# A change to a kernel

A Trainium2 kernel in raw Bass. Each change is traced through the code before it is run; then its result is given, and at the end why.

## The inputs

From the reference program:

~~~python
D_MODEL = 1024
BATCH = 1
SEQ = 512
DEPTH = 2
CHUNK = 64
HEAD_DIM = 64
NORM_EPS = 1e-6
D_RWKV = D_MODEL // 2
N_RWKV_HEADS = D_RWKV // HEAD_DIM
D_CONV = D_MODEL // 2
CONV_WIDTH = 31
LORA_DECAY = 64
LORA_ICLR = 64
LORA_GATE = 128
GN_EPS = 1e-5 * HEAD_DIM
CONV_LN_EPS = 1e-5
COLS_RWKV = 3 * D_RWKV + LORA_DECAY + LORA_ICLR + LORA_GATE
COLS_A = COLS_RWKV + 2 * D_CONV
N_FOX_HEADS = D_MODEL // HEAD_DIM
D_FOX = N_FOX_HEADS * HEAD_DIM
COLS_C = 4 * D_FOX + N_FOX_HEADS
Q_BLOCK = 128
D_FF = 2816
N_A_LAYERS = (DEPTH + 1) // 2
N_C_LAYERS = DEPTH // 2
GRID_W = 64
ROPE_THETA = 10000.0
EPS = 1e-6
MLA_HEADS = 6
MLA_NOPE = 64
MLA_ROPE = 32
MLA_V = 64
MLA_Q_RANK = 256
MLA_KV_RANK = 128
GQA_HEADS = 6
GQA_KV_HEADS = 2
GQA_DIM = 64
GMLP_GROUPS = 4
GMLP_DIM = 64
GMLP_CHUNK = 128
W_A = MLA_HEADS * MLA_V
W_B = GQA_HEADS * GQA_DIM
W_C = GMLP_GROUPS * GMLP_DIM
D_MIX = W_A + W_B + W_C
D_IN = 1568
MEM_TOKENS = 256
MEM_HEADS = 4
MEM_DIM = 128
CONV_W = 3
def setup_inputs(seed=0):
    out = dict(first_inputs(seed))
    for name, value in second_inputs(seed + 1).items():
        if name != "x":
            out[name + "_2"] = value
    return out
def setup_inputs(seed=0):
    import zlib
    import numpy as np
    out = dict(_drawn_inputs(seed))
    spreads = {}
    factors = {'a_lnx_g': 5.072,
     'c_q_norm_g': 7.198,
     'c_k_norm_g': 7.938,
     'mla_q_norm_2': 8.0,
     'gqa_q_norm_2': 8.0,
     'gqa_k_norm_2': 8.0,
     'gmlp_v_norm_2': 5.163,
     'gmlp_b_s_2': 5.412,
     'mem_x_norm_2': 8.0,
     'mem_kv_norm_2': 8.0,
     'ffn_conv_b_2': 8.0}
    for name, (base, spread) in spreads.items():
        noise = np.random.default_rng([zlib.crc32(name.encode()), seed]).standard_normal(out[name].shape)
        drawn = base * np.exp(spread * noise) if base else spread * noise
        out[name] = __import__('jax').numpy.asarray(drawn.astype(out[name].dtype))
    for name, factor in factors.items():
        out[name] = (out[name] * factor).astype(out[name].dtype)
    return out
~~~

## The kernel

This version passes the check below. Parts that the changes do not touch are left out, as marked.

~~~python
from contextlib import ExitStack
import numpy as np
import concourse.bass as bass
from concourse import mybir
ALU = mybir.AluOpType
ACT = mybir.ActivationFunctionType
AX = mybir.AxisListType
F32 = mybir.dt.float32
F32R = mybir.dt.float32r
P128 = 128
T = 512
TT = T // P128
D = 1024
DT = D // P128
FF = 2816
FT = FF // P128
HD = 64
# ... lines 18 to 21 left out
CONVW = 31
# ... lines 23 to 55 left out
def build(nc, dram, out, phases, final=True):
    ctx = ExitStack()
    with ctx:
# ... lines 59 to 66 left out
        H = sb("H", [128, DT, T])
        SC = sb("SC", [128, DT, T])
        HID = sb("HID", [128, FT, T])
# ... lines 70 to 72 left out
        WK = sb("WK", [128, 38, T])
        RS = sb("RS", [128, 2, T])
        VEC = sb("VEC", [128, NVEC])
        VH = sb("VH", [128, 96])
        OMU = sb("OMU", [128, 18])
        CON = sb("CON", [128, NCON])
        ST = sb("ST", [128, 3, 64])
        AS = sb("AS", [128, 4, 8])
        NRM = sb("NRM", [128, 2, TT])
        PST = sb("PST", [128, 2, TT])
        PS = ctx.enter_context(nc.psum_tensor("PS", [128, 8, 512], F32))
# ... lines 84 to 87 left out
        def S(name):
            if name not in sems:
                sems[name] = ctx.enter_context(nc.semaphore(name))
            return sems[name]
        def vec(name, i, n=1):
            o = VEC_OFF[name]
            return VEC[:, o + i:o + i + n] if isinstance(i, int) else VEC[:, bass.ds(i + o, n)]
        def con(name):
            return CON[:, CON_OFF[name]:CON_OFF[name] + dict(CON_SPEC)[name]]
        ident, ones, blk = con("ident"), con("ones"), con("blk")
# ... lines 98 to 102 left out
        for kind, idx in phases:
# ... lines 104 to 166 left out
                pe.wait_ge(S("panel_out"), p.P - 1)
        def bank(slot, i=0):
            return PS[:, 4 * slot + i, :]
        def feature_hi(pe, p, s_, hi, ks, first, i=0, n=T, fresh=None):
# ... lines 171 to 186 stand in the diff
            feature_hi(pe, p, s_, hi, ks, first, i, n, fresh)
            feature_lo(pe, p, s_, lo, ks, last, i, n, fresh)
        def two_tiles(pe, p):
            pe_bank(pe, p)
            for i in range(2):
                feature_piece(pe, p, i, h_hi, h_lo, range(DT), True, True, i)
        def first_tiles(pe, p, n, tiles):
            pe_bank(pe, p)
            pe.wait_ge(S("w_lo"), p.N + tiles)
            for k in range(DT):
                w = slice(128 * k, 128 * k + 128)
# ... lines 198 to 203 left out
            for i in range(tiles):
                feature_lo(pe, p, i, h_lo, range(DT), True, i, fresh=h_fresh(n))
                if i == 0:
                    norm_spread(pe, p, n)
        def first_tokens(pe, p, n, pieces, cols):
            pe_bank(pe, p)
            def part(s_, last_part):
# ... lines 211 to 240 left out
        def token_piece(pe, p, s_, hi, lo, ks, cols, first, last, tiles=TT):
# ... lines 242 to 265 left out
        def norm_square(act, pos, k):
            wait_x(act, pos, k)
            if pos < len(plan):
                gain = input_gain(*plan[pos][:2])
                nc.scalar.activation(WK_R[:, XHI + k, :], X[:, k, :], ACT.Copy, scale=gain(k)).then_inc(S("norm_hi"), 1)
            nc.scalar.activation(SC[:, k, :], X[:, k, :], ACT.Square).then_inc(S("norm_squares"), 1)
# ... lines 272 to 298 left out
        def running(dve, name, at, squares, sq_at, d):
            if 0 < d < DT - 1:
                dve.wait_ge(S(squares), sq_at + d + 1)
                if d > 1:
                    dve.wait_ge(S(name), at + d - 1)
                nc.vector.tensor_tensor(SC[:, 0, :], SC[:, 0, :], SC[:, d, :], ALU.add).then_inc(S(name), 1)
        def early(pos):
            return pos > 0 and plan[pos - 1][0] in ("mixb", "mem", "ffnc")
        def norm_act(act, pos, n, P0):
# ... lines 308 to 314 left out
            nc.scalar.activation(NRM[:, 0, :], PS[:, 4 * (1 - P0 % 2) + 3, 0:T:128], ACT.Sqrt, bias=eps[:, 0:1], scale=1.0 / D).then_inc(S("norm_root"), 1)
# ... lines 316 to 321 left out
        def norm_recip(dve, n):
            dve.wait_ge(S("norm_root"), n + 1)
            nc.vector.reciprocal(NRM[:, 1, :], NRM[:, 0, :]).then_inc(S("norm_recip"), 1)
# ... lines 325 to 337 left out
        def h_hi_t(k, t):
            return WK_R[:, XHI + k, 128 * t:128 * t + 128]
        def h_lo_t(k, t):
# ... lines 341 to 346 stand in the diff
            P0, N0, _, per = where
            return Panel(P0 + d, N0 + d * per, d, P0 + d, N0 + d * per, (N0 + d * per) // 2)
        def out_product(pe, kind, p, hi, lo, fresh, between=None):
            pe_bank(pe, p)
            ks = out_pieces(kind)
            for s_, k in enumerate(ks):
                f = fresh if p.is_first() else None
                feature_hi(pe, p, s_, hi, k, s_ == 0, fresh=f)
                if between and s_ == len(ks) - 1:
                    between()
                feature_lo(pe, p, s_, lo, k, s_ == len(ks) - 1, fresh=f)
        def out_done(eng, p, kind):
            eng.wait_ge(S("piece_done"), p.N + len(out_pieces(kind)))
        def post_pe(pe, kind, where, m, hi, lo, fresh):
            last = out_panel(where, DT - 1)
            sums = 4 * last.slot + 1
            def early_sums():
                pe.wait_ge(S("post_running"), (DT - 2) * (m + 1))
                token_sums(pe, sums, 0, True, False)
            for d in range(DT):
                out_product(pe, kind, out_panel(where, d), hi, lo, fresh, early_sums if d == DT - 1 else None)
            pe.wait_ge(S("post_squares"), DT * (m + 1))
            token_sums(pe, sums, DT - 1, False, True).then_inc(S("post_sum"), 1)
# ... lines 370 to 373 left out
        def want_sqrt(act, n):
            if n > 0:
                act.wait_ge(S("table_wanted"), n)
            nc.scalar.activation(eps[:, 4:5], eps[:, 1:2], ACT.Sqrt).then_inc(S("table_wanted"), 1)
        def post_act(act, kind, where, m, pos, gain):
            n = len(out_pieces(kind))
            for d in range(DT):
# ... lines 381 to 386 left out
                nc.scalar.activation(SC[:, d, :], bank(p.slot), ACT.Square).then_inc(S("post_squares"), 1)
                if d < DT - 1:
                    nc.scalar.activation(F[:, d, :], bank(p.slot), ACT.Copy, scale=gain(d)).then_inc(S("panel_out"), 1)
                ahead(split_hi, act, p, n - 1)
            act.wait_ge(S("post_sum"), m + 1)
            nc.scalar.activation(PST[:, 0, :], PS[:, 4 * p.slot + 1, 0:T:128], ACT.Sqrt, bias=eps[:, 0:1], scale=1.0 / D).then_inc(S("post_root"), 1)
            nc.scalar.activation(F[:, DT - 1, :], bank(p.slot), ACT.Copy, scale=gain(DT - 1)).then_inc(S("panel_out"), 1)
        def post_dve(dve, kind, where, m):
# ... lines 395 to 403 left out
            nc.vector.reciprocal(PST[:, 1, :], PST[:, 0, :]).then_inc(S("post_recip"), 1)
            ahead(split_lo, dve, p, last)
            dve.wait_ge(S("post_spread"), m + 1)
            def add(k):
                dve.wait_ge(S("post_scaled"), DT * m + k + 1)
                nc.vector.tensor_tensor(X[:, k, :], X[:, k, :], F[:, k, :], ALU.add).then_inc(S("x_post"), 1)
# ... lines 410 to 415 left out
        def res_pe(pe, kind, where, hi, lo, fresh):
            for d in range(DT):
                out_product(pe, kind, out_panel(where, d), hi, lo, fresh)
# ... lines 419 to 433 left out
        def res_dve(dve, kind, where, after):
            for d in range(DT):
                p, last = out_panel(where, d), len(out_pieces(kind)) - 1
                for s_ in range(last):
                    ahead(split_lo, dve, p, s_)
                out_done(dve, p, kind)
                nc.vector.tensor_tensor(X[:, d, :], X[:, d, :], bank(p.slot), ALU.add).then_inc(S("panel_out"), 1)
# ... lines 441 to 453 stand in the diff
            load_pieces(sp, group(b, "ffn", 1), lambda e, s_: dram["ffn_dn"][idx, e, :, PIECE * s_:min(PIECE * s_ + PIECE, FT * 128)])
        def ffn_pe(pe, n, b):
            g = group(b, "ffn", 0)
# ... lines 457 to 496 left out
        eps = sb("eps", [128, 5])
        cones = CON[:, CON_OFF["ones"]:CON_OFF["ones"] + 1].to_broadcast([128, T])
        mods = {}
        env = dict(nc=nc, S=S, X=X, H=H, SC=SC, HID=HID, WK=WK, WK_R=WK_R, SC_R=SC_R, H_LO=H_LO, HID_LO=HID_LO, XHI=XHI, RS=RS, VEC=VEC, VH=VH, OMU=OMU,
# ... lines 501 to 505 left out
                   parts_act=parts_act, parts_dve=parts_dve, sb=sb, cones=cones, token_spread=token_spread,
                   out_panel=out_panel, out_product=out_product)
        for kind, maker in makers().items():
# ... lines 509 to 516 left out
        def _(sp):
            sp.dma_start(VEC[:], dram["vec"]).then_inc(S("vec_loaded"), 16)
# ... lines 519 to 538 left out
        def _(pool):
            for i, v in enumerate((EPS, 1.0, GN_EPS, LN_EPS)):
                nc.gpsimd.memset(eps[:, i:i + 1], v).then_inc(S("eps_set"), 1)
# ... lines 542 to 564 left out
        def _(dve):
            dve.wait_ge(S("vec_loaded"), 16)
            nc.vector.tensor_scalar(VH[:], vec("ng", 0, 96), 0.5, None, ALU.mult).then_inc(S("half_gains"), 1)
            nc.vector.tensor_scalar(OMU[:, 0:14], vec("mu", 0, 14), -1.0, 1.0, ALU.mult, ALU.add).then_inc(S("one_minus"), 1)
            nc.vector.tensor_scalar(OMU[:, 14:18], vec("k_a", 0, 4), -1.0, 1.0, ALU.mult, ALU.add).then_inc(S("one_minus"), 1)
# ... lines 570 to 593 left out
        def _(pe):
            pe.wait_ge(S("const_loaded"), 16)
            for pos, (kind, idx, n, b) in enumerate(plan):
# ... lines 597 to 605 left out
                hi0 = mods[kind]["hi0"]
                hi, lo = lambda k: WK_R[:, hi0 + k, :], lambda k: H_LO[:, k, :]
                fresh = "mix_hi", "mix_lo", b["mix"]
# ... lines 609 to 624 left out
        self.slot = P0 % 2
# ... lines 626 to 631 left out
class Steps:
    def __init__(self, eng, sem, at=0):
# ... lines 634 to 637 left out
    def done(self, *instructions):
        for i in instructions:
            self.sig(i)
        self.eng.wait_ge(self.sem, self.n)
def attention(env, spec):
    S, PS, AS, nc, ident = env["S"], env["PS"], env["AS"], env["nc"], env["ident"]
# ... lines 644 to 715 left out
def pair_attention(env, spec):
    S, PS, AS, nc, ident = env["S"], env["PS"], env["AS"], env["nc"], env["ident"]
# ... lines 718 to 829 left out
def turning(env, name, nf, src, rows=None, banks=(7, 3)):
    S, PS, ident = env["S"], env["PS"], env["ident"]
# ... lines 832 to 845 left out
def make_ffnc(env):
    S, PS, HID, SC, H, vec, nc = (env[k] for k in ("S", "PS", "HID", "SC", "H", "vec", "nc"))
    bank, panels = env["bank"], env["panels"]
# ... lines 849 to 861 left out
    def act(act, idx, n, b):
        WK_R = env["WK_R"]
        def one(p, first=False, last=False):
            e = p.e
            for part in range(2):
# ... lines 867 to 874 left out
                nc.scalar.activation(SC[:, 4 * p.slot + part, :], SC[:, 4 * p.slot + 2 + part, :], ACT.Identity,
                                     bias=vec("fcb", idx * 2 * FT + part * FT + e),
                                     scale=vec("fcw", (idx * 3 + 1) * 2 * FT + part * FT + e)).then_inc(S("centre_tap"), 1)
# ... lines 878 to 917 left out
def make_mem(env):
    S, PS, SC, WK, H, vec, nc, flat = (env[k] for k in ("S", "PS", "SC", "WK", "H", "vec", "nc", "flat"))
    bank, ones, eps = env["bank"], env["ones"], env["eps"]
# ... lines 921 to 928 left out
    HI0 = 0
# ... lines 930 to 1040 left out
def make_mixc(env):
    S, PS, SC, HID, WK, H, ST, vec, nc, flat = (env[k] for k in ("S", "PS", "SC", "HID", "WK", "H", "ST", "vec", "nc", "flat"))
    bank, eps, con = env["bank"], env["eps"], env["con"]
# ... lines 1044 to 1050 left out
    HI0 = 8
# ... lines 1052 to 1058 left out
        both = [(2 * g + i, slice(HD * i, HD * i + HD), 32 * i + 2 * g + i) for i in range(2)]
# ... lines 1060 to 1124 left out
    def act(act, idx, n, b):
# ... lines 1126 to 1153 left out
        st = Steps(act, S("fox_act"))
        act.wait_ge(S("panel_out"), P + 13)
        st.done(nc.scalar.activation(tmp, logf, ACT.Abs))
        st.done(nc.scalar.activation(tmp, tmp, ACT.Exp, scale=-1.0))
        st.sig(nc.scalar.activation(tmp, tmp, ACT.Ln, bias=eps[:, 1:2]))
        def placed(fs):
            for f in fs:
                act.wait_ge(S("fox_turned"), f + 1)
                o, scale = (k_hi(f), vec("ckg", 0)) if f < DT else (q_hi[:, f - DT, :], qg)
# ... lines 1163 to 1183 left out
    def dve(dve, idx, n, b):
        st = Steps(dve, S("fox_dve"))
        st.done(nc.vector.tensor_scalar(qg, vec("cqg", 0), HD ** -0.5, None, ALU.mult))
        g = env["group"](b, "mixc", 0)
        tt, stt = nc.vector.tensor_tensor, nc.vector.scalar_tensor_tensor
# ... lines 1189 to 1191 left out
        def sums(i):
# ... lines 1193 to 1215 left out
        def low(fs):
            for f in fs:
                dve.wait_ge(S("fox_hi"), f + 1)
                o, hi, scale = (k_lo[:, f, :], k_hi(f), vec("ckg", 0)) if f < DT else (q_lo[:, f - DT, :], q_hi[:, f - DT, :], qg)
# ... lines 1220 to 1249 left out
def make_mixb(env):
    S, PS, SC, HID, WK, H, RS, vec, nc, flat = (env[k] for k in ("S", "PS", "SC", "HID", "WK", "H", "RS", "vec", "nc", "flat"))
    WK_R, HID_LO, H_LO = env["WK_R"], env["HID_LO"], env["H_LO"]
    eps, con, ones, ident = env["eps"], env["con"], env["ones"], env["ident"]
    tt, ts, stt = nc.vector.tensor_tensor, nc.vector.tensor_scalar, nc.vector.scalar_tensor_tensor
    HI0 = 10
# ... lines 1256 to 1485 left out
    def act(act, idx, n, b):
# ... lines 1487 to 1539 left out
        st = Steps(act, S("hyb_act"), 2 * n)
# ... lines 1541 to 1551 left out
        for f in range(16):
# ... lines 1553 to 1556 left out
            if f == 14:
                act.wait_ge(S("gmlp_sum"), n + 1)
                nc.scalar.activation(MST[:, 1, 0:4], PS[:, A + 2, 0:T:128], ACT.Sqrt, bias=eps[:, 0:1],
                                     scale=1.0 / 256).then_inc(S("gmlp_root"), 1)
            act.wait_ge(S("heads_turned"), 16 * n + f + 1)
            copy(head_hi(f), PS[0:head_rows(f), head_bank(b, f), :], head_scale(f)).then_inc(S("heads_hi"), 1)
        def squared(g):
            act.wait_ge(*((S("at_out"), b["unit"] + TT * (g + 1)) if g < NG - 1 else (S("at_pv"), b["unit"] + TT * NG)))
            nc.scalar.activation(SQO[:, g, :], PS[:, 6 + g % 2, :], ACT.Square).then_inc(S("hyb_o_squares"), 1)
        def beside(u):
            if u == 3:
                act.wait_ge(S("gmlp_normed"), 2 * (n + 1))
                for k in (6, 7):
                    copy(WK_R[:, HI0 + k, :], H[:, k, :]).then_inc(S("mix_hi"), 1)
        att["act"](act, b["unit"], squared, beside)
        act.wait_ge(S("hyb_o_sums"), n + 1)
        nc.scalar.activation(MST[:, 1, 44:52].rearrange("p (i t) -> p i t", i=2), PS[:, 2:4, 0:T:128], ACT.Sqrt, bias=eps[:, 0:1],
                             scale=1.0 / 384).then_inc(S("hyb_o_root"), 1)
        for j in range(6):
            act.wait_ge(S("hyb_o_placed"), 6 * n + j + 1)
            copy(WK_R[:, HI0 + ORDER[2 + j], :], H[:, ORDER[2 + j], :]).then_inc(S("mix_hi"), 1)
    def dve(dve, idx, n, b):
        A, B = halves(b)
        st = Steps(dve, S("hyb_dve"), STEPS * n)
# ... lines 1581 to 1657 left out
        for f in range(16):
            if f == 6:
                for gp in range(2):
                    dve.wait_ge(S("spatial"), 2 * n + gp + 1)
                    stt(out=mixed[gp].rearrange("p (t c) -> p t c", t=TT), in0=PS[:, A + gp, :].rearrange("p (t c) -> p t c", t=TT),
                        scalar=vec("vn", 2 * idx + gp), in1=bs[:, gp, :].unsqueeze(1).to_broadcast([128, TT, 128]),
                        op0=ALU.mult, op1=ALU.add).then_inc(S("mixed_scaled"), 1)
                dve.wait_ge(S("mixed_scaled"), 2 * (n + 1))
                dve.wait_ge(S("hyb_act"), 2 * (n + 1))
                for gp in range(2):
                    tt(U[:, gp, :], U[:, gp, :], mixed[gp], ALU.mult).then_inc(S("gmlp_y"), 1)
# ... lines 1669 to 1673 left out
        nc.vector.reciprocal(MST[:, 0, 0:4], MST[:, 1, 0:4]).then_inc(S("gmlp_recip"), 1)
        def beside(u):
# ... lines 1676 to 1681 left out
            if u == 4:
                for j, k in enumerate((6, 7)):
                    dve.wait_ge(S("mix_hi"), b["mix"] + j + 1)
                    tt(H_LO[:, k, :], H[:, k, :], WK_R[:, HI0 + k, :].bitcast(F32), ALU.subtract).then_inc(S("mix_lo"), 1)
# ... lines 1686 to 1690 left out
        nc.vector.reciprocal(MST[:, 0, 44:52], MST[:, 1, 44:52]).then_inc(S("hyb_o_recip"), 1)
        dve.wait_ge(S("at_out"), b["unit"] + att["n"])
        for j in range(7):
# ... lines 1694 to 1698 left out
            if j >= 1:
                k = ORDER[1 + j]
                dve.wait_ge(S("mix_hi"), b["mix"] + j + 2)
                tt(H_LO[:, k, :], H[:, k, :], WK_R[:, HI0 + k, :].bitcast(F32), ALU.subtract).then_inc(S("mix_lo"), 1)
    return dict(sp=sp, pool=pool, pe=pe, act=act, dve=dve, hi0=HI0, out_pe=out_pe)
def make_mixa(env):
    S, PS, SC, HID, WK, H, RS, ST, vec, nc, flat = (env[k] for k in ("S", "PS", "SC", "HID", "WK", "H", "RS", "ST", "vec", "nc", "flat"))
    eps, con, ones, blk, ident, bank, OMU = (env[k] for k in ("eps", "con", "ones", "blk", "ident", "bank", "OMU"))
# ... lines 1707 to 1710 left out
    PAD = CONVW - 1
    glu = flat(WK, 0, 4 * (T + PAD)).rearrange("p (f t) -> p f t", f=4)
    acc, csq = WK[:, 5:9, :], WK[:, 0:4, :]
    sg, cum, A_, G_ = WK[:, 9:13, :], WK[:, 13:17, :], WK[:, 17:21, :], WK[:, 21:25, :]
    updn, gup, kkn = SC[:, 2, :], SC[:, 3, :], WK[:, 25:29, :]
    e_in, e_inv, bonus = acc, cum, cum
# ... lines 1717 to 1719 left out
    sums, recips = ST[:, 0, 0:32], ST[:, 1, 0:32]
    Vt, At, Bt, Kt = WK[:, 30:34, :], H[:, 0:4, :], WK[:, 34:38, :], H[:, 4:8, :]
# ... lines 1722 to 1724 left out
    NV, Z, W = WK[:, 25:29, :], WK[:, 17:21, :], SC[:, 4:8, :]
    state4 = lambda r, a, n: flat(r, a, 256 * n).rearrange("p (c h v) -> p c h v", c=n, h=NHP)
    E2 = [state4(H, 0, 8), state4(SC, 0, 8)]
    F2 = [state4(WK, 9, 8), state4(HID, 4, 8)]
    S2 = [state4(WK, 25, 8), state4(HID, 18, 6)]
    steps = [flat(RS, 0, 256).rearrange("p (h v) -> p h v", h=NHP), RS[:, 0, 256:512].rearrange("p (h v) -> p h v", h=NHP)]
    y = WK[:, 34:38, :]
# ... lines 1732 to 1737 stand in the diff
        return 16 * (h % 2) + 4 * q + h // 2
    def panel(b, i):
        P0, N0, _, _ = env["group"](b, "mixa", 0)
        return Panel(P0 + i, N0 + i, i, P0 + i, N0 + i, (N0 + i) // 2)
    def sp(sp, idx, n, b):
        load, group = env["load_pieces"], env["group"]
        for i, e in enumerate(ORDER):
# ... lines 1745 to 1747 left out
        load(sp, group(b, "mixa", 1), lambda e, s_: env["dram"]["a_out"][e])
    def pool(pool, idx, n, b):
        pool.wait_ge(S("norm_sum"), b["norm"] + 1)
        pool.dma_start(SC[:, 2:4, :], env["dram"]["a_lora"].rearrange("p (a c) -> p a c", a=2)).then_inc(S("lora_loaded"), 16)
        nc.gpsimd.memset(glu[:, :, 0:PAD], 0.0).then_inc(S("pool_set"), 1)
        pool.wait_ge(S("glu_made"), 4)
# ... lines 1754 to 1759 stand in the diff
            f, o = k % 4, PS[:, LORA[k % 2], :]
            c = slice(128 * f, 128 * f + 128)
            if k >= 2:
                pe.wait_ge(S("lora_copied"), k - 1)
            if k < 8:
                rows = slice(64 * (k // 4), 64 * (k // 4) + 64)
# ... lines 1766 to 1769 left out
        def head_sums(f, o, src, sem):
            for t in range(TT):
                mm = pe.matmul(PS[:, o, 128 * t:128 * t + 128], src[:, f, 128 * t:128 * t + 128], blk, start=(t == 0), stop=(t == TT - 1))
            mm.then_inc(S(sem), 1)
        def head_spread(f, o, sem):
            for t in range(TT):
                for par in range(2):
                    i = 8 * f + 2 * t + par
                    mm = pe.matmul(PS[64 * par:64 * par + 64, o, 128 * t:128 * t + 128], recips[:, i:i + 1].to_broadcast([128, 64]), ident,
                                   start=True, stop=True)
            mm.then_inc(S(sem), 1)
# ... lines 1781 to 1797 left out
        for i in range(22):
# ... lines 1799 to 1804 left out
            if i == 5:
                for f in range(4):
                    pe.wait_ge(S("head_squares"), f + 1)
# ... lines 1808 to 1811 left out
            if i == 8:
                pe.wait_ge(S("head_recips"), 1)
# ... lines 1814 to 1820 left out
            if i == 16:
                pe.wait_ge(S("factors_made"), 12)
                gram(0, (3, 5))
            if i == 19:
                pe.wait_ge(S("lora_copied"), 12)
                for f in range(4):
                    pe.wait_ge(S("factors_made"), 16 + f + 1)
                    pe.matmul(PS[:, BB[f], :], blk, SC[:, 4 + f, :], start=True, stop=True).then_inc(S("kk_sums"), 1)
        pe.wait_ge(S("panel_out"), P + 22)
        pe.wait_ge(S("factors_made"), 28)
        gram(1, (0, 4))
        pe.wait_ge(S("mats_masked"), 2)
        pe.wait_ge(S("factors_made"), 32)
# ... lines 1834 to 1837 left out
        pe.wait_ge(S("factors_made"), 36)
# ... lines 1839 to 1878 left out
        outer(0, BB, [(W, Bt)]).then_inc(S("ef_done"), 1)
        pe.wait_ge(S("wy_copied"), 12)
        outer(0, BA, [(Kt, Vt), (Bt, Z)]).then_inc(S("ef_done"), 1)
        pe.wait_ge(S("ef_copied"), 4)
        outer(1, BB, [(W, Bt)]).then_inc(S("ef_done"), 1)
        pe.wait_ge(S("ef_copied"), 8)
        outer(1, BA, [(Kt, Vt), (Bt, Z)]).then_inc(S("ef_done"), 1)
        rounds = [0]
        def tokens(banks, l, r_, first, last):
            for x in range(4):
                if rounds[0]:
                    pe.wait_ge(S("round_done"), rounds[0])
                for q in range(TT):
                    for par in range(2):
                        for j in range(4):
                            hp = (x + j) % 4
                            h, r, o = 2 * hp + par, slice(C * j, C * j + C), 128 * q + C * j
# ... lines 1896 to 1900 left out
        tokens(BB, W, Qt, True, True)
        pe.wait_ge(S("ef_copied"), 16)
        pe.wait_ge(S("factors_made"), 40)
        tokens(BB, Vt, Gt, True, False)
        tokens(BB, Z, Qt, False, False)
        for c in range(1, NCH):
            ts = slice(C * c, C * c + C)
            if c > 1:
                pe.wait_ge(S("state_ready"), 2 * (c - 1))
            if c < NCH - 1:
                for hp in range(NHP):
                    for par in range(2):
                        rows = slice(64 * par, 64 * par + 64)
                        mm = pe.matmul(PS[rows, BA[2 * (c % 2) + par], 64 * hp:64 * hp + 64], F2[c // 8][rows, c % 8, hp, :], state(c)[rows, hp, :],
                                       start=True, stop=True)
                mm.then_inc(S("fs_done"), 1)
            for par, hp in ((0, 0), (1, 1), (0, 2), (1, 3), (1, 0), (0, 1), (1, 2), (0, 3)):
# ... lines 1918 to 1946 stand in the diff
        def lora(k):
            f = k % 4
            act.wait_ge(S("lora_done"), k + 1)
            src = PS[:, LORA[k % 2], :]
            if k < 8:
                o = sc.activation((sg, A_)[k // 4][:, f, :], src, ACT.Sigmoid, bias=vec(("dbase", "ibase")[k // 4], f))
            else:
                o = sc.activation(G_[:, f, :], src, ACT.Copy)
            o.then_inc(S("lora_copied"), 1)
        shifts = 0
        for i, e in enumerate(ORDER):
# ... lines 1958 to 1961 left out
            if 1 <= i < 5:
                act.wait_ge(S("panel_out"), P + i)
                sc.activation(SC[:, 3 + i, :], K_[:, i - 1, :], ACT.Square, scale=vec("k_k", i - 1)).then_inc(S("head_squares"), 1)
            if i == 5:
                act.wait_ge(S("panel_out"), P + 5)
                sc.activation(lora_in[0:64, :], lora_in[0:64, :], ACT.Tanh).then_inc(S("lora_act"), 1)
            if i == 6:
                act.wait_ge(S("panel_out"), P + 6)
                sc.activation(gate_in, gate_in, ACT.Sigmoid).then_inc(S("lora_act"), 1)
                act.wait_ge(S("kk_floor"), 4)
                sc.activation(sums, sums, ACT.Sqrt).then_inc(S("head_roots"), 1)
            if 7 <= i < 11:
                act.wait_ge(S("panel_out"), P + i)
                sc.activation(cgate[:, i - 7, :], cgate[:, i - 7, :], ACT.Sigmoid).then_inc(S("cgate_made"), 1)
            if i in (11, 12):
                for f in (2 * i - 22, 2 * i - 21):
                    act.wait_ge(S("decay_sums"), 2 * f + 2)
                    sc.activation(e_in[:, f, :], cum[:, f, :], ACT.Exp, scale=-DECAY).then_inc(S("decays"), 1)
                    sc.activation(e_inv[:, f, :], cum[:, f, :], ACT.Exp, scale=DECAY).then_inc(S("decays"), 1)
                    sc.activation(sg[:, f, :], sg[:, f, :], ACT.Exp, scale=-DECAY).then_inc(S("decays"), 1)
            if i == 13:
                act.wait_ge(S("decays"), 12)
                sc.activation(ends, e_in[:, :, C - 1:T:C], ACT.Copy).then_inc(S("decays"), 1)
            if e < 14:
                act.wait_ge(S("proj_scaled"), shifts + 1)
                sc.activation(HID[:, e, :], SC[:, p.slot, :], ACT.Copy, scale=OMU[:, e:e + 1]).then_inc(S("shift_base"), 1)
# ... lines 1988 to 1991 left out
        for f in range(16):
            act.wait_ge(S("rwkv_turned"), f + 1)
            sc.activation((Vt, At, Bt, Kt)[f // 4][:, f % 4, :], PS[:, (3, 5)[f % 2], :], ACT.Copy,
                          scale=-1.0 if f // 4 == 2 else 1.0).then_inc(S("rwkv_placed"), 1)
        for k, (dst, banks) in enumerate(((NV, BA), (W, BB), (Z, BA))):
            act.wait_ge(S("wy_done"), k + 1)
            for q in range(TT):
                sc.activation(dst[:, q, :], PS[:, banks[q], :], ACT.Copy).then_inc(S("wy_copied"), 1)
        for half in range(2):
            for k, (dst, banks) in enumerate(((F2, BB), (E2, BA))):
                act.wait_ge(S("ef_done"), 2 * half + k + 1)
                for j in range(4):
                    o = dst[half].rearrange("p c h v -> p c (h v)")[:, j:8:4, :]
                    sc.activation(o, PS[:, banks[j], :].rearrange("p (c v) -> p c v", c=2), ACT.Copy).then_inc(S("ef_copied"), 1)
        act.wait_ge(S("y_done"), 1)
# ... lines 2007 to 2029 stand in the diff
        tt, stt = ve.tensor_tensor, ve.scalar_tensor_tensor
        st = Steps(dve, S("rwkv_dve"))
        def decay(f):
            dve.wait_ge(S("lora_copied"), f + 1)
            ve.tensor_tensor_scan(cum[:, f, :], con("reset"), sg[:, f, :], 0.0, ALU.mult, ALU.add).then_inc(S("decay_sums"), 1)
            dve.wait_ge(S("decay_sums"), 2 * f + 1)
            tt(sg[:, f, :], cum[:, f, :], sg[:, f, :], ALU.subtract).then_inc(S("decay_sums"), 1)
        def kk_floor():
            for f in range(4):
                dve.wait_ge(S("kk_sums"), f + 1)
                ve.tensor_scalar(sums[:, 8 * f:8 * f + 8], PS[:, KKB[f], 0:T:64], 1e-24, None, ALU.max).then_inc(S("kk_floor"), 1)
        def kk_recip():
            dve.wait_ge(S("head_roots"), 1)
            ve.reciprocal(recips, sums).then_inc(S("head_recips"), 1)
        def kk_made():
            dve.wait_ge(S("panel_out"), P + 4)
            for f in range(4):
                dve.wait_ge(S("kk_sums"), 4 + f + 1)
                stt(out=kkn[:, f, :], in0=K_[:, f, :], scalar=vec("k_k", f), in1=PS[:, KKB[f], :], op0=ALU.mult, op1=ALU.mult).then_inc(S("factors_made"), 1)
        def glu_made(f):
# ... lines 2050 to 2053 left out
            tt(glu[:, f, PAD:PAD + T], cval[:, f, :], cgate[:, f, :], ALU.mult).then_inc(S("glu_made"), 1)
        def k_made(fs):
# ... lines 2056 to 2059 left out
            dve.wait_ge(S("factors_made"), 4)
# ... lines 2061 to 2068 left out
        def beta_made():
            for f in range(4):
                tt(beta[:, f, :], kkn[:, f, :], A_[:, f, :], ALU.mult).then_inc(S("factors_made"), 1)
            dve.wait_ge(S("factors_made"), 12)
        def alpha_made():
            for f in range(4):
                tt(alpha[:, f, :], kkn[:, f, :], sg[:, f, :], ALU.mult).then_inc(S("factors_made"), 1)
        def chunks(x, f):
            return x[:, f, :].rearrange("p (c t) -> p c t", t=C)
        def at_ends(dst, src):
            dve.wait_ge(S("decays"), 13)
            for f in range(4):
                tt(chunks(dst, f), chunks(src, f), ends[:, f, :].unsqueeze(2).to_broadcast([128, NCH, C]), ALU.mult).then_inc(S("factors_made"), 1)
        def rk_made():
            dve.wait_ge(S("panel_out"), P + 18)
            for f in range(4):
                stt(out=SC[:, 4 + f, :], in0=R_[:, f, :], scalar=vec("r_k", f), in1=K_[:, f, :], op0=ALU.mult, op1=ALU.mult).then_inc(S("factors_made"), 1)
        def rho_made():
            for f in range(4):
                tt(rho[:, f, :], R_[:, f, :], e_in[:, f, :], ALU.mult).then_inc(S("factors_made"), 1)
        def kappa_made():
            for f in range(4):
                tt(kappa[:, f, :], K_[:, f, :], e_inv[:, f, :], ALU.mult).then_inc(S("factors_made"), 1)
        def kappa_end_made():
            dve.wait_ge(S("kk_sums"), 12)
            dve.wait_ge(S("factors_made"), 28)
            at_ends(kappa_end, kappa)
        def masked(kind, banks, dst, m):
            for par in range(2):
# ... lines 2098 to 2104 stand in the diff
                j, f = taps[done[0]]
                src, w = glu[:, f, j:j + T], vec("cw", 4 * j + f)
                if j == 0:
# ... lines 2108 to 2114 stand in the diff
        extras = {6: [kk_floor], 7: [kk_recip], 8: [], 9: [kk_made, lambda: decay(0)], 10: [lambda: decay(1), lambda: decay(2)],
                  11: [lambda: decay(3), lambda: glu_made(0)], 12: [lambda: k_made((0, 1)), lambda: glu_made(1)],
                  13: [lambda: k_made((2, 3)), lambda: glu_made(2)], 14: [a_scaled, lambda: glu_made(3)], 15: [alpha_made, beta_made],
                  16: [lambda: at_ends(beta_end, beta)], 17: [lambda: masked(0, (3, 5), M_, "mlow")],
                  18: [rk_made], 19: [rho_made], 20: [kappa_made], 21: [kappa_end_made]}
        shifts = 0
        for i, e in enumerate(ORDER):
# ... lines 2122 to 2126 left out
            if e < 14:
                tt(SC[:, p.slot, :], bank(p.slot), RS[:, 1, :], ALU.mult).then_inc(S("proj_scaled"), 1)
            else:
                tt(HID[:, e, :], bank(p.slot), RS[:, 1, :], ALU.mult).then_inc(S("panel_out"), 1)
            for job in extras.get(i, ()):
                job()
            if e < 14:
                dve.wait_ge(S("shift_base"), shifts + 1)
                stt(out=HID[:, e, 1:T], in0=SC[:, p.slot, 0:T - 1], scalar=vec("mu", e), in1=HID[:, e, 1:T],
                    op0=ALU.mult, op1=ALU.add).then_inc(S("panel_out"), 1)
                shifts += 1
        dve.wait_ge(S("panel_out"), P + 22)
        for f in range(4):
            dve.wait_ge(S("kk_sums"), 8 + f + 1)
            tt(bonus[:, f, :], V_[:, f, :], PS[:, BB[f], :], ALU.mult).then_inc(S("factors_made"), 1)
        masked(1, (0, 4), Nt, "mup")
        dve.wait_ge(S("mats_masked"), 2)
        st.done(ve.transpose(Mp, M_.rearrange("p h s -> p s h")))
        dve.wait_ge(S("pool_set"), 3)
        for s in range(C - 1):
            m, a = C - 1 - s, s + 1
            o = prod[:, 0:m * a].rearrange("p (t a) -> p t a", t=m)
            st.done(tt(o, Mp[:, s, a:C].unsqueeze(2).to_broadcast([128, m, a]), Tp[:, s, 0:a].unsqueeze(1).to_broadcast([128, m, a]), ALU.mult))
            st.done(tt(Tp[:, a:C, 0:a], Tp[:, a:C, 0:a], o, ALU.add))
# ... lines 2151 to 2161 stand in the diff
                dve.wait_ge(S("state_ready"), 2 * (c - 1))
            d = steps[c % 2]
            st.done(tt(d, state(c), ends[:, :, c:c + 1].to_broadcast([128, NHP, 64]), ALU.mult))
            st.done(tt(d, d, E2[c // 8][:, c % 8], ALU.add))
            conv(1)
            dve.wait_ge(S("fs_done"), c)
            for par in range(2):
# ... lines 2169 to 2196 stand in the diff
def _cols(a):
    a = np.asarray(a)
    a = a.reshape(-1, 128)
    return a.T
# ... lines 2201 to 2206 left out
def _constants():
# ... lines 2208 to 2210 left out
    rows = np.repeat(np.arange(T // 64, dtype=np.float32), 64)
    colm = np.tile(np.arange(64, dtype=np.float32), T // 64)
# ... lines 2213 to 2298 left out
~~~

## The check

Each version is built for the chip and then run in the instruction-level simulator with its race detector on. The run must end, and the outputs must be finite and agree with the reference within bounds. A version can fail by a data race, a semaphore race, a deadlock, NaN or inf, wrong values, a read of memory that it has not written, or a refusal by the build. The simulator fills memory that was never written with NaN and refuses most reads of bytes that still belong to an earlier tile. The race detector takes semaphore waits and drains, with what follows from them, as order. Queue order serves between TensorE's matmuls and transposes, except in the row-tile case below; on another engine it does not order a compute instruction's write after an earlier compute instruction's read, whatever the distance. It also counts as data races, when nothing orders them, two engines on one PSUM bank and 32-partition quadrant, reads included; two matmuls from different row tiles of one tiling mode into one bank and quadrant; and two Pool instructions in which different Q7 cores both read or both write the same 16 partitions, the cores being counted from each operand's start partition. A wait on an engine's compute instruction covers its earlier compute instructions. Most reads of SBUF or PSUM bytes last written under another tensor's name are refused, padding included.

## Change 1, to the kernel above

~~~diff
--- before.py
+++ after.py
@@ -171,16 +171,16 @@
             slot = p.nslot(s_)
             pe.wait_ge(S("w_lo"), p.N + (s_ + 1))
             for b_, k in enumerate(ks):
-                w, o = slice(128 * b_, 128 * b_ + 128), PS[:, 4 * p.slot + i, 0:n]
+                w, o = slice(128 * (k % 8), 128 * (k % 8) + 128), PS[:, 4 * p.slot + i, 0:n]
                 if fresh:
-                    pe.wait_ge(S(fresh[0]), fresh[2] + k + 1)
+                    pe.wait_ge(S(fresh[0]), fresh[2] + min(ks) + b_ + 1)
                 pe.matmul(o, WHI[:, slot, w], hi(k), start=(first and b_ == 0), stop=False)
                 pe.matmul(o, WLO[:, slot, w], hi(k), start=False, stop=False)
         def feature_lo(pe, p, s_, lo, ks, last, i=0, n=T, fresh=None):
             for b_, k in enumerate(ks):
-                w, o = slice(128 * b_, 128 * b_ + 128), PS[:, 4 * p.slot + i, 0:n]
+                w, o = slice(128 * (k % 8), 128 * (k % 8) + 128), PS[:, 4 * p.slot + i, 0:n]
                 if fresh:
-                    pe.wait_ge(S(fresh[1]), fresh[2] + k + 1)
+                    pe.wait_ge(S(fresh[1]), fresh[2] + min(ks) + b_ + 1)
                 mm = pe.matmul(o, WHI[:, p.nslot(s_), w], lo(k), start=False, stop=(last and b_ == len(ks) - 1))
             mm.then_inc(S("piece_done"), 1)
         def feature_piece(pe, p, s_, hi, lo, ks, first, last, i=0, n=T, fresh=None):
@@ -341,6 +341,8 @@
             return H_LO[:, k, 128 * t:128 * t + 128]
         F = WK
         def out_pieces(kind):
+            if kind == "mixa":
+                return [[4, 5, 6, 7, 0, 1, 2, 3]]
             nk = {"ffn": FT, "ffnc": FT, "mem": 4}.get(kind, DT)
             return [list(range(k, min(k + 8, nk))) for k in range(0, nk, 8)]
         def out_panel(where, d):
@@ -441,13 +443,13 @@
                 if after:
                     running(dve, "norm_running", (DT - 2) * early_before[after[0]], "norm_squares", DT * after[1], d - 1)
                 ahead(split_lo, dve, p, last)
-        def parts_act(act, made, at, n, hi0):
-            for k in range(n):
+        def parts_act(act, made, at, n, hi0, order=None):
+            for k in order or range(n):
                 made(act, k)
                 nc.scalar.activation(WK_R[:, hi0 + k, :], H[:, k, :], ACT.Copy).then_inc(S("mix_hi"), 1)
-        def parts_dve(dve, at, n, hi0):
-            for k in range(n):
-                dve.wait_ge(S("mix_hi"), at + k + 1)
+        def parts_dve(dve, at, n, hi0, order=None):
+            for j, k in enumerate(order or range(n)):
+                dve.wait_ge(S("mix_hi"), at + j + 1)
                 nc.vector.tensor_tensor(H_LO[:, k, :], H[:, k, :], WK_R[:, hi0 + k, :].bitcast(F32), ALU.subtract).then_inc(S("mix_lo"), 1)
         def ffn_sp(sp, idx, b):
             load_pieces(sp, group(b, "ffn", 0), lambda e, s_: dram["ffn_gu"][idx, e, :, PIECE * s_:PIECE * s_ + PIECE])
@@ -1732,6 +1734,9 @@
     HI0 = 25
     BA, BB = [0, 4, 3, 5], [6, 7, 1, 2]
     KKB, LORA = [1, 2, 3, 5], [6, 7]
+    OUT_ORDER = (4, 5, 6, 7, 0, 1, 2, 3)
+    OWN = 3
+    SPREAD = [BA[1], BA[2], BA[3], BB[3]]
     def state(c):
         return E2[0][:, 0] if c == 1 else S2[0][:, c - 2] if c < 10 else S2[1][:, c - 10]
     def hc(h, q):
@@ -1754,6 +1759,16 @@
         nc.gpsimd.memset(Tp, 0.0).then_inc(S("pool_set"), 1)
         pool.wait_ge(S("pool_set"), 2)
         nc.gpsimd.memset(flat(HID, 16, 1024)[:, 0:1024:C + 1], 1.0).then_inc(S("pool_set"), 1)
+        pool.wait_ge(S("factors_made"), 24)
+        part, o = WK[:, 29, :], acc[:, OWN, :]
+        for j in range(CONVW):
+            w = vec("cw", 4 * j + OWN).to_broadcast([128, T])
+            if j > 0:
+                pool.wait_ge(S("conv_pool"), 2 * j)
+            nc.gpsimd.tensor_tensor(part, glu[:, OWN, j:j + T], w, ALU.mult).then_inc(S("conv_pool"), 1)
+            pool.wait_ge(S("conv_pool"), 2 * j + 1)
+            before = vec("cb", OWN).to_broadcast([128, T]) if j == 0 else o
+            nc.gpsimd.tensor_tensor(o, part, before, ALU.add).then_inc(S("conv_pool"), 1)
     def pe(pe, idx, n, b):
         P = b["P"]
         def lora(k):
@@ -1918,29 +1933,30 @@
                 rows = slice(64 * par, 64 * par + 64)
                 mm = pe.matmul(PS[rows, BB[hp], ts], state(c)[rows, hp, :], rho[rows, hp, ts], start=False, stop=(c == NCH - 1))
         mm.then_inc(S("y_done"), 1)
+        pe.wait_ge(S("conv_tap"), 3 * CONVW)
+        pe.wait_ge(S("conv_pool"), 2 * CONVW)
+        for f in range(4):
+            mm = pe.matmul(PS[:, BA[0], :], ones, acc[:, f, :], start=(f == 0), stop=(f == 3))
+        mm.then_inc(S("ln_sums"), 1)
         for f in range(4):
             pe.wait_ge(S("y_copied"), f + 1)
-            pe.matmul(PS[:, BA[f], :], blk, y[:, f, :], start=True, stop=True).then_inc(S("gn_sums"), 1)
+            pe.matmul(PS[:, BB[f], :], blk, y[:, f, :], start=True, stop=True).then_inc(S("gn_sums"), 1)
+        for f in range(4):
+            pe.wait_ge(S("ln_squares"), f + 1)
+            for t in range(TT):
+                mm = pe.matmul(PS[:, BA[0], 128 * t:128 * t + 128], csq[:, f, 128 * t:128 * t + 128], ones, start=(f == 0 and t == 0),
+                               stop=(f == 3 and t == TT - 1))
+        mm.then_inc(S("ln_sums"), 1)
         for f in range(4):
             pe.wait_ge(S("head_squares"), 4 + f + 1)
             head_sums(f, BB[f], SC[:, 4:8, :], "gn_sums")
+        pe.wait_ge(S("ln_recip"), 1)
+        for t in range(TT):
+            mm = pe.matmul(PS[:, BA[0], 128 * t:128 * t + 128], recips[:, t:t + 1].to_broadcast([128, 128]), ident, start=True, stop=True)
+        mm.then_inc(S("ln_sums"), 1)
         pe.wait_ge(S("head_recips"), 2)
         for f in range(4):
-            head_spread(f, BA[f], "gn_sums")
-        pe.wait_ge(S("conv_tap"), 4 * CONVW)
-        for f in range(4):
-            mm = pe.matmul(PS[:, BB[0], :], ones, acc[:, f, :], start=(f == 0), stop=(f == 3))
-        mm.then_inc(S("gn_sums"), 1)
-        for f in range(4):
-            pe.wait_ge(S("head_squares"), 8 + f + 1)
-            for t in range(TT):
-                mm = pe.matmul(PS[:, BB[1], 128 * t:128 * t + 128], csq[:, f, 128 * t:128 * t + 128], ones, start=(f == 0 and t == 0),
-                               stop=(f == 3 and t == TT - 1))
-        mm.then_inc(S("gn_sums"), 1)
-        pe.wait_ge(S("head_recips"), 3)
-        for t in range(TT):
-            mm = pe.matmul(PS[:, BB[2], 128 * t:128 * t + 128], recips[:, t:t + 1].to_broadcast([128, 128]), ident, start=True, stop=True)
-        mm.then_inc(S("gn_sums"), 1)
+            head_spread(f, SPREAD[f], "gn_sums")
     def act(act, idx, n, b):
         P = b["P"]
         sc = nc.scalar
@@ -2007,23 +2023,23 @@
         for f in range(4):
             sc.activation(y[:, f, :], PS[:, BB[f], :], ACT.Copy).then_inc(S("y_copied"), 1)
         for f in range(4):
+            act.wait_ge(S("ln_centred"), f + 1)
+            sc.activation(csq[:, f, :], acc[:, f, :], ACT.Square).then_inc(S("ln_squares"), 1)
+        for f in range(4):
             act.wait_ge(S("centred"), f + 1)
             sc.activation(SC[:, 4 + f, :], y[:, f, :], ACT.Square).then_inc(S("head_squares"), 1)
+        act.wait_ge(S("ln_sums"), 2)
+        sc.activation(sums[:, 0:TT], PS[:, BA[0], 0:T:128], ACT.Sqrt, bias=eps[:, 3:4], scale=1.0 / 512).then_inc(S("ln_root"), 1)
+        act.wait_ge(S("ln_recip"), 1)
         for f in range(4):
             act.wait_ge(S("gn_sums"), 4 + f + 1)
             sc.activation(sums[:, 8 * f:8 * f + 8], PS[:, BB[f], 0:T:64], ACT.Sqrt, bias=eps[:, 2:3], scale=1.0 / HD).then_inc(S("head_roots"), 1)
-        for f in range(4):
-            act.wait_ge(S("centred"), 4 + f + 1)
-            sc.activation(csq[:, f, :], acc[:, f, :], ACT.Square).then_inc(S("head_squares"), 1)
-        act.wait_ge(S("gn_sums"), 14)
-        act.wait_ge(S("gn_sums"), 12)
-        sc.activation(sums[:, 0:TT], PS[:, BB[1], 0:T:128], ACT.Sqrt, bias=eps[:, 3:4], scale=1.0 / 512).then_inc(S("head_roots"), 1)
         for f in range(4):
             act.wait_ge(S("ln_normed"), f + 1)
             sc.activation(H[:, 4 + f, :], acc[:, f, :], ACT.Silu, scale=vec("cln_g", f), bias=vec("cln_b", f)).then_inc(S("conv_out"), 1)
         def made(act, k):
             act.wait_ge(*((S("rwkv_out"), k + 1) if k < 4 else (S("conv_out"), k - 3)))
-        env["parts_act"](act, made, b["mix"], DT, HI0)
+        env["parts_act"](act, made, b["mix"], DT, HI0, OUT_ORDER)
     def dve(dve, idx, n, b):
         P = b["P"]
         ve = nc.vector
@@ -2098,7 +2114,7 @@
                 dve.wait_ge(S("mats_done"), 2 * kind + par + 1)
                 tt(dst[:, 16 * par:16 * par + 16, :], PS[:, banks[par], :].rearrange("p (h s) -> p h s", h=16),
                    con(m).unsqueeze(1).to_broadcast([128, 16, C]), ALU.mult).then_inc(S("mats_masked"), 1)
-        taps = [(j, f) for j in range(CONVW) for f in range(4)]
+        taps = [(j, f) for j in range(CONVW) for f in range(OWN)]
         done = [0]
         def conv(count):
             for _ in range(min(count, len(taps) - done[0])):
@@ -2108,7 +2124,7 @@
                     dve.wait_ge(S("glu_made"), 4)
                     i = ve.tensor_scalar(acc[:, f, :], src, w, vec("cb", f), ALU.mult, ALU.add)
                 else:
-                    dve.wait_ge(S("conv_tap"), done[0] - 3)
+                    dve.wait_ge(S("conv_tap"), done[0] - 2)
                     i = stt(out=acc[:, f, :], in0=src, scalar=w, in1=acc[:, f, :], op0=ALU.mult, op1=ALU.add)
                 i.then_inc(S("conv_tap"), 1)
                 done[0] += 1
@@ -2151,11 +2167,11 @@
         ve.transpose(Tt.rearrange("p h t -> p t h"), Tp).then_inc(S("inverse"), 1)
         masked(2, (6, 7), Gt, "mupi")
         masked(3, (1, 2), Qt, "mupin")
-        conv(68)
+        conv(62)
         for f in range(4):
             dve.wait_ge(S("round_done"), 4)
             tt(rho[:, f, :], rho[:, f, :], PS[:, BB[f], :], ALU.add).then_inc(S("factors_made"), 1)
-        conv(20)
+        conv(22)
         dve.wait_ge(S("ef_copied"), 16)
         for c in range(1, NCH - 1):
             if c > 1:
@@ -2169,28 +2185,28 @@
                 rows = slice(64 * par, 64 * par + 64)
                 f_s = PS[rows, BA[2 * (c % 2) + par], 0:256].rearrange("p (h v) -> p h v", h=NHP)
                 tt(state(c + 1)[rows], d[rows], f_s, ALU.add).then_inc(S("state_ready"), 1)
+        assert done[0] == len(taps)
+        dve.wait_ge(S("ln_sums"), 1)
+        dve.wait_ge(S("conv_tap"), len(taps))
+        dve.wait_ge(S("conv_pool"), 2 * CONVW)
+        for f in range(4):
+            stt(out=acc[:, f, :], in0=PS[:, BA[0], :], scalar=-1.0 / 512, in1=acc[:, f, :], op0=ALU.mult, op1=ALU.add).then_inc(S("ln_centred"), 1)
         for f in range(4):
             dve.wait_ge(S("gn_sums"), f + 1)
-            stt(out=y[:, f, :], in0=PS[:, BA[f], :], scalar=-1.0 / HD, in1=y[:, f, :], op0=ALU.mult, op1=ALU.add).then_inc(S("centred"), 1)
-        conv(6)
+            stt(out=y[:, f, :], in0=PS[:, BB[f], :], scalar=-1.0 / HD, in1=y[:, f, :], op0=ALU.mult, op1=ALU.add).then_inc(S("centred"), 1)
+        dve.wait_ge(S("ln_root"), 1)
+        ve.reciprocal(recips[:, 0:TT], sums[:, 0:TT]).then_inc(S("ln_recip"), 1)
+        dve.wait_ge(S("ln_sums"), 3)
+        for f in range(4):
+            tt(acc[:, f, :], acc[:, f, :], PS[:, BA[0], :], ALU.mult).then_inc(S("ln_normed"), 1)
         dve.wait_ge(S("head_roots"), 5)
         ve.reciprocal(recips, sums).then_inc(S("head_recips"), 1)
-        conv(len(taps))
-        dve.wait_ge(S("conv_tap"), 4 * CONVW)
-        dve.wait_ge(S("gn_sums"), 13)
-        for f in range(4):
-            stt(out=acc[:, f, :], in0=PS[:, BB[0], :], scalar=-1.0 / 512, in1=acc[:, f, :], op0=ALU.mult, op1=ALU.add).then_inc(S("centred"), 1)
         for f in range(4):
             dve.wait_ge(S("gn_sums"), 8 + f + 1)
-            st.done(stt(out=y[:, f, :], in0=y[:, f, :], scalar=vec("lnx_g", f), in1=PS[:, BA[f], :], op0=ALU.mult, op1=ALU.mult))
+            st.done(stt(out=y[:, f, :], in0=y[:, f, :], scalar=vec("lnx_g", f), in1=PS[:, SPREAD[f], :], op0=ALU.mult, op1=ALU.mult))
             st.done(stt(out=y[:, f, :], in0=y[:, f, :], scalar=vec("lnx_b", f), in1=bonus[:, f, :], op0=ALU.add, op1=ALU.add))
             tt(H[:, f, :], y[:, f, :], G_[:, f, :], ALU.mult).then_inc(S("rwkv_out"), 1)
-        dve.wait_ge(S("head_roots"), 6)
-        ve.reciprocal(recips[:, 0:TT], sums[:, 0:TT]).then_inc(S("head_recips"), 1)
-        dve.wait_ge(S("gn_sums"), 15)
-        for f in range(4):
-            tt(acc[:, f, :], acc[:, f, :], PS[:, BB[2], :], ALU.mult).then_inc(S("ln_normed"), 1)
-        env["parts_dve"](dve, b["mix"], DT, HI0)
+        env["parts_dve"](dve, b["mix"], DT, HI0, OUT_ORDER)
     return dict(sp=sp, pool=pool, pe=pe, act=act, dve=dve, hi0=HI0)
 def makers():
     return dict(ffnc=make_ffnc, mem=make_mem, mixc=make_mixc, mixb=make_mixb, mixa=make_mixa)
~~~

### Trace

1. The hunks, in order.
- `feature_hi`/`feature_lo`: weight columns come from `k % 8`; fresh waits become `min(ks) + b_ + 1`.
- `out_pieces`: mixa becomes one piece `[4,5,6,7,0,1,2,3]`.
- `parts_act`/`parts_dve`: take an `order`; touch WK_R, H_LO, `mix_hi`, `mix_lo`.
- Constants `OUT_ORDER`, `OWN = 3`, `SPREAD` = banks 4, 3, 5, 2.
- Pool: 31 multiply/add pairs on `glu[:, 3]`, `WK[:, 29]`, `acc[:, 3]`, semaphore `conv_pool`.
- PE tail: LayerNorm sums, squares and spread all go to `BA[0]` (bank 0) under `ln_sums`; group-norm sums move to BB; spreads go to `SPREAD`.
- ACT tail: new `ln_squares`, `ln_root`, reordered.
- DVE: 93 taps instead of 124, wait `done[0] - 2`, counts 62 and 22, tail reordered with `ln_centred`, `ln_recip`.

2. Weight columns. For `range(DT)`, b_ = k, so `k % 8` is unchanged, and min = 0 gives the same wait. For ffn piece 2, ks = 8..15, k=8 gives column block 0 and wait 8+0+1 = 9, as before. The last ffn piece, 16..21, gives blocks 0..5. For mixa, position 0 has k=4: block 4, wait mix+1. Position 4 has k=0: block 0, wait mix+5. `parts_act` increments `mix_hi` first for k=4 and fifth for k=0, so the counts agree. Callers in left-out lines (mixb's `out_pe`) cannot be checked.

3. `parts_dve`: j=0, k=4 waits `mix_hi` at+1, which is the copy of k=4; j=7, k=3 waits at+8. `made` for k=4 waits `conv_out` 1, for k=0 `rwkv_out` 1. DVE issues both `ln_normed` and `rwkv_out` before `parts_dve`, so no cycle forms.

4. Pool's entry. Does `factors_made` 24 release `acc[:, 3]`, which is also `e_in`? Increments are kk 4, alpha 8, beta 12, beta_end 16, rk 20, rho 24. The last printed reader of `e_in` is `rho_made`, whose fourth product is the 24th. ACT's `ends` copy is decays 13, waited in `at_ends` before that. The entry is ordered. The taps need `glu_made` 4, waited earlier in the same pool code, and the pad is covered by `pool_set` 2. VEC is read by DVE ahead of these increments after `vec_loaded`, so the load is ordered transitively.

5. Pool's loop. j=0: multiply makes 1, wait 1, add with cb makes 2. j=1: wait 2, multiply makes 3, wait 3, add makes 4. j=30: wait 60, 61, wait 61, 62. Each overwrite of `part` follows the add that read it. All operands are SBUF fp32, legal for Pool. Is slot 29 free? Printed names use 25:29 and 30:34; the left-out aliases and XHI do not show another user, so this stays open with small weight. Later `WK_R` slot 29 is written for k=4 after `conv_out` 1, behind DVE's `conv_pool` 62 wait.

6. DVE taps. taps = 31·3 = 93. Tap index 3 (j=1, f=0) waits `conv_tap` 1, the write of index 0. Index 92 waits 90, the write of index 89. Good. Calls: 62 + 22 = 84; C = 32 gives 16 chunks, so the c loop runs 14 trips, and nine more reach 93. The assert holds.

7. PE enters bank 0. The last fs products in bank 0 are c=14 (2·(14%2) = 0). DVE reads them making `state_ready` 28, and PE at c=15 waits 2·14 = 28. ACT's reads of BA are behind `ef_copied` 16. The first LayerNorm sum starts after `conv_tap` 93 and `conv_pool` 62, so all of acc is complete. It raises `ln_sums` to 1.

8. Group-norm sums in BB. `gn_sums` f writes `BB[f]` after `y_copied` f+1, ACT's read of that bank. DVE centres from `BB[f]` after `gn_sums` f+1. `head_sums` rewrites `BB[f]` after `head_squares` 4+f+1, which ACT raises after `centred` f+1. Here the read-then-rewrite is guarded bank by bank, because each f has its own bank.

9. Bank 0 has a different shape. DVE issues, for f = 0..3, `stt(out=acc[:, f, :], in0=PS[:, BA[0], :], ...)` with `ln_centred` 1..4: four reads of one bank. ACT waits `ln_centred` f+1 and squares into `csq[:, f]`, raising `ln_squares` f+1. PE then does `pe.wait_ge(S("ln_squares"), f + 1)` and writes `PS[:, BA[0], 128*t...]`. What does the f=0 wait imply?
- f=0: `ln_squares` 1 implies `ln_centred` 1, so only the first DVE read is finished. PE writes all four 128-column parts of bank 0, with start at t=0.
- DVE reads for f=1, 2, 3 are still to come or running.
- f=2: `ln_squares` 3 implies three reads, not the fourth.
- f=3: `ln_squares` 4 implies all four, too late.

10. Could another wait hold PE? Before this block PE waits `y_copied` 1..4. ACT raises those before it waits on `ln_centred` at all, so they say nothing of DVE's reads. `ln_sums` 1 runs from PE to DVE, the wrong way. DVE does not wait between its four reads. So the f=0 write and the f=1..3 reads are unordered, same bank and all quadrants. The Trainium skill's PSUM page says a TensorE write beside a VectorE read of one bank and quadrant is a collision that hardware neither arbitrates nor stalls. If PE gets ahead, rows 1..3 are also centred with squared sums in place of plain sums. The removed code kept squares in `BB[1]`, away from the sums in `BB[0]`.

11. Remaining places. `ln_root` reads bank 0 after `ln_sums` 2. The reciprocal follows, then the spread after `ln_recip` 1; DVE reads after `ln_sums` 3. ACT's overwrite of `sums` waits `ln_recip` 1. DVE's full `recips` write follows its wait `ln_sums` 3, after PE read `recips[:, 0:4]`. Group spreads go to 4, 3, 5 and 2; bank 2's sums were read by ACT before `head_roots` 5, which precedes `head_recips` 2. `gn_sums` 9..12 match DVE's waits. csq over glu is behind both conv waits. No deadlock appears in the tail.

12. Weighing. The only firm fault is the bank 0 rewrite guarded by a per-f wait while four reads share that bank. It exists on every schedule for a detector that works by semaphore order, and wrong values could follow if PE gets ahead. Unseen aliases of slot 29 are a lesser risk. The forecast is a data race on PSUM bank 0 between PE's squares matmuls and DVE's centring.

Verdict before the run: it fails with a data race (chance of passing: 4 in 100).

### Result

The version failed with a data race.

~~~text
PsumBankConflict: PSUM bank conflict (core 0): PE WRITE(PS) and the earlier DVE READ(PS) both use PSUM bank 0, partitions 0-31, and nothing orders them: the earlier instruction is DVE instruction #554 and engine PE is only synchronized with DVE instructions through #551.
Prior Instruction I-6208 : DVE TensorScalarPtr out=[dt.float32@WK_set+4096:[[19456, 128], [1, 512]]] in=[dt.float32@PS_set:[[4096, 128], [1, 512]], -0.001953125, dt.float32@WK_set+4096:[[19456, 128], [1, 512]]] op0=AluOpType.mult reverse0=False op1=AluOpType.add reverse1=False apply_transpose=False is_tensor_scalar_addr=False is_scalar_tensor_tensor=True is_tensor_tensor_scan=False negate_second_output=False  update:S[ln_centred]++1
Current Instruction I-13295 :  PE Matmult wait:S[ln_squares]>=1 out=[dt.float32@PS_set:[[4096, 128], [1, 128]]] in=[dt.float32@CON_set+128:[[1536, 128], [1, 128]], dt.float32@WK_set:[[19456, 128], [1, 128]]] start_tensor_calc=True stop_tensor_calc=False tile_size=(128, 128) tile_position=(0, 0) 
~~~

## Trying a fix

Step 9 found this fault. DVE #554 is the fourth centring read of bank 0; PE's write of `csq` sums waits `ln_squares` >= 1, which reaches only #551, the first. A repair has to supply all four `ln_centred` counts before that write; one wait ahead of the loop does so and keeps the per-`f` waits.

~~~diff
--- before.py
+++ after.py
@@ -1942,4 +1942,5 @@
             pe.wait_ge(S("y_copied"), f + 1)
             pe.matmul(PS[:, BB[f], :], blk, y[:, f, :], start=True, stop=True).then_inc(S("gn_sums"), 1)
+        pe.wait_ge(S("ln_centred"), 4)
         for f in range(4):
             pe.wait_ge(S("ln_squares"), f + 1)
~~~

With `ln_centred` at 4, every DVE read of the plain sums in bank 0 is complete before the first squares matmul starts. DVE needs only `ln_sums` 1 and the tap counts for those reads, all supplied earlier, so no cycle forms. The later bank 0 rewrites follow `ln_recip` 1 and, through ACT's Silu waits, `ln_normed` 4. The remaining risk is a hidden second fault, chiefly an unseen user of `WK` slot 29 or a left-out caller of the weight columns. Chance of passing: 86 in 100.

The patched version passed the check.

The run confirms that the wait for `ln_centred` 4 closes the race in the check, with no second fault behind it; the patched version was not run on a chip. It cures the fault. Given up is any overlap of the first squares matmuls with the later centring reads, which one bank forbids anyway. Two corrections. Of "later bank 0 rewrites", the spread follows only `ln_recip` 1, and it comes before `ln_normed`. A repair also need not supply all four counts: squares written and read in a free bank of their own would keep that write off the sums as well.

## Why change 1 failed

The deciding rule is in the stated check: two engines on one PSUM bank and 32-partition quadrant need an order, and a wait gives it only for the instructions that it reaches. Before the change, separate banks protected these lines: sums in `BB[0]`, squares in `BB[1]`. By the skill's PSUM page a colliding reader on a chip mostly gets wrong data. Even without overlap, tiles 1 to 3 could be centred with square sums (not run).

The trace in hindsight. The forecast was right. Step 9 decided it, and step 10 excluded other waits. Recounts hold: 93 taps from 62 + 22 + 9, `state_ready` 28 from 14 trips, `conv_pool` 62. Steps 2 and 5 left doubts resting on left-out lines: mixb's `out_pe` callers and the users of WK slot 29. The patched version leaves both unchanged and passes, which settles them for the check. Step 11's clean account of the rest of the tail agrees with that pass too.

To carry over. When a change gathers several stages of a normalisation into one PSUM bank, compare the number of reads of the old contents with what the first overwriting matmul's wait implies; a per-tile wait does not protect a bank that every tile reads.
